# Two-layer trunk: differential attention with pooling, then MLA with gated delta rule

A Trainium2 kernel in Tile, and a series of changes to it. Each change is traced through the code, then its result is given.

Activations are kept transposed and split into `F32R` high and low parts, and `mm3` adds three matmuls into one PSUM bank to recover near-fp32 products. The even layer projects both token halves, builds rotary tables and runs attention and pooling; the odd layer runs `mla_qkv`, `gate_proj`, `gdn_prep`, `gdn_solve` and `gdn_half`, passing intermediate tiles through DRAM scratch such as `qkv`, `gsc`, `gates` and `cat`. PSUM is cut into five tags of one or two banks each, and SBUF tiles share slots by tag and `bufs`. Generators interleave the stages, and the framework derives the waits that the data needs from the reads and writes of each tile. Token norms are applied late: projections stay unscaled until `rrow`, `rrow1`, `rstd` or `hrstd` multiplies them.

## The inputs

The reference program's inputs, by name, type and shape:

~~~text
x: float32 [1, 1024, 1024]
p: float32 [2, 1, 1024, 256]
positions: int32 [1, 1024]
norm_g: float32 [2, 1024]
ple_w_gate: float32 [2, 1024, 1024]
ple_w_proj: float32 [2, 256, 1024]
ev_w_in: float32 [1, 1024, 3584]
ev_pool_w: float32 [1, 4, 64, 64]
ev_pool_scale: float32 [1, 256]
ev_q_norm: float32 [1, 64]
ev_k_norm: float32 [1, 64]
ev_lambda: float32 [1, 4, 64]
ev_subln: float32 [1, 128]
ev_w_out: float32 [1, 1024, 1024]
od_w_in: float32 [1, 1024, 3016]
od_q_a_norm: float32 [1, 256]
od_w_uq: float32 [1, 256, 768]
od_kv_a_norm: float32 [1, 128]
od_w_ukv: float32 [1, 128, 1024]
od_q_norm: float32 [1, 192]
od_k_norm: float32 [1, 192]
od_conv_w: float32 [1, 4, 1536]
od_a_log: float32 [1, 4]
od_dt_bias: float32 [1, 4]
od_o_norm: float32 [1, 128]
od_w_out: float32 [1, 1024, 1024]
~~~

## The kernel

This version passes the check below. Parts that the changes do not touch are left out, as marked.

~~~python
import math
from contextlib import ExitStack
import numpy as np
import concourse.bass as bass
import concourse.tile as tile
from concourse import mybir
from concourse._compat import with_exitstack
F32 = mybir.dt.float32
F32R = mybir.dt.float32r
I32 = mybir.dt.int32
AF = mybir.ActivationFunctionType
ALU = mybir.AluOpType
AX = mybir.AxisListType
PSUM = bass.MemoryType.PSUM
DRAM = bass.MemoryType.DRAM
EPS = 1e-6
NEG = -1e30
P = 128
T_ = 1024
D = 1024
NT = T_ // P
KC = D // P
C_ID, C_MASK, C_ONE, C_LE, C_GT, C_INVF, C_ICNT, C_IW = 0, 128, 640, 768, 896, 1024, 1064, 1096
C_END = 1098
LAM_INIT = 0.8 - 0.6 * math.exp(0.0)
BANKS = dict(acc=2, s=2, tr=1, o=1, x=2)
WINDOWS = (2, 4, 8, 16)
ROOT = (8.0 / 3) ** 4
# ... lines 29 to 46 left out
def trunk_kernel(ctx, tc, a, out, layers=2):
    nc = tc.nc
    v, s, g, pe, dma = nc.vector, nc.scalar, nc.gpsimd, nc.tensor, nc.sync
    cp = ctx.enter_context(tc.tile_pool(name="const", bufs=1))
    wp = ctx.enter_context(tc.tile_pool(name="weights", bufs=9))
    pp = ctx.enter_context(tc.tile_pool(name="psum", bufs=2, space=PSUM))
    dp = ctx.enter_context(tc.tile_pool(name="scratch", bufs=1, space=DRAM))
    uid = [0]
    pools = {}
    def nm(p):
        uid[0] += 1
        return f"{p}{uid[0]}"
    def open_pool(name, side="left"):
        st = ExitStack()
        p = st.enter_context(tc.tile_pool(name=name, bufs=1, side=side, reuse_waits="tile"))
        return st, p
    def T(tag, bufs, shape=(512,), dt=F32, pool=None, parts=P):
        return (pool or pools["y"]).tile([parts, *shape], dt, tag=tag, bufs=bufs, name=nm(tag))
    def S(tag, n, bufs=4):
        return pools["sm"].tile([P, n], F32, tag="s_" + tag, bufs=bufs, name=nm(tag))
    def bank(tag):
        return pp.tile([P, 512], F32, tag=tag, bufs=BANKS[tag], name=nm(tag))
    def xt():
        return T("x", 32, dt=F32R, pool=pools["x"])
    cst = cp.tile([P, C_END], F32, name="cst")
    ident = cst[:, C_ID:C_ID + P]
    ones = cst[:, C_ONE:C_ONE + P]
    LE, GT = cst[:, C_LE:C_LE + P], cst[:, C_GT:C_GT + P]
    def vec(pool, name, ap, n):
        t = pool.tile([P, n], F32, name=name)
        dma.dma_start(t, ap)
        return t
    def row(pool, name, ap, n):
        t = pool.tile([P, n], F32, name=name)
        dma.dma_start(t, ap.partition_broadcast(P))
        return t
    def rsqrt(x, n, tag):
        y, t = S(tag + "y", n), S("newton", 16, 2)[:, 0:n]
        v.tensor_scalar(y.bitcast(I32), x.bitcast(I32), -0.5, 1597463007.0, ALU.mult, ALU.add)
        for c in (1.0, 9.0 / 64):
            v.tensor_tensor(out=t, in0=y, in1=y, op=ALU.mult)
            v.scalar_tensor_tensor(out=t, in0=t, scalar=c, in1=x, op0=ALU.mult, op1=ALU.mult)
            v.scalar_tensor_tensor(out=t, in0=t, scalar=-10.0 / 3, in1=t, op0=ALU.add, op1=ALU.mult)
            v.scalar_tensor_tensor(out=y, in0=t, scalar=5.0, in1=y, op0=ALU.add, op1=ALU.mult)
        return y
    def mean_rsqrt(ss, n, width, tag):
        m = S(tag + "m", n, 2)
        v.tensor_scalar(m, ss, ROOT / width, ROOT * EPS, ALU.mult, ALU.add)
        return rsqrt(m, n, tag)
    def copy(i, out_, in_):
        if i % 2 == 0:
            s.copy(out_, in_)
        else:
            v.tensor_copy(out_, in_)
    def split(hi, lo, src, scale=None):
        if scale is None:
            s.copy(hi, src)
            v.tensor_tensor(out=lo, in0=src, in1=hi.bitcast(F32), op=ALU.subtract)
        else:
            s.activation(hi, src, AF.Identity, scale=scale)
            v.scalar_tensor_tensor(out=lo, in0=src, scalar=scale, in1=hi.bitcast(F32),
                                   op0=ALU.mult, op1=ALU.subtract)
    def mm3(ps, lh, ll, rh, rl, first, last):
        pe.matmul(ps, lh, rh, start=first, stop=False)
        pe.matmul(ps, lh, rl, start=False, stop=False)
        pe.matmul(ps, ll, rh, start=False, stop=last)
    def stage(src):
        raw = wp.tile([P, 512], F32, tag="raw", bufs=4, name=nm("raw"))
        dma.dma_start(raw, src)
        return raw
    def wload(ap, c0, n, nk=KC, row=0):
        res = []
        for k in range(row, row + nk):
            raw = wp.tile([P, 512], F32, tag="raw", bufs=4, name=nm("raw"))[:, :n]
            hi = wp.tile([P, 512], F32R, tag="hi", name=nm("wh"))[:, :n]
            lo = wp.tile([P, 512], F32R, tag="lo", name=nm("wl"))[:, :n]
            dma.dma_start(raw, ap[k * P:(k + 1) * P, c0:c0 + n])
            split(hi, lo, raw)
            res.append((hi, lo))
        return res
    def proj_tok(act, w, t, n, ps):
        h, c = divmod(t, 4)
        sl = slice(c * P, c * P + P)
        for k in range(len(w)):
            xh, xl = act[k][h]
            mm3(ps[:, :n], xh[:, sl], xl[:, sl], w[k][0][:, :n], w[k][1][:, :n], k == 0, k == len(w) - 1)
    def proj_T(act, w, j, h, ps, order=None):
        sl = slice(j * P, j * P + P)
        ks = order or list(range(len(w)))
        for i, k in enumerate(ks):
            xh, xl = act[k][h]
            mm3(ps, w[k][0][:, sl], w[k][1][:, sl], xh, xl, i == 0, i == len(ks) - 1)
    def token_rstd(sums):
        ps = bank("o")
        for c in range(4):
            pe.matmul(ps[:, c:c + 1], sums[:, c * P:(c + 1) * P], ones[:, 0:1], start=True, stop=True)
        return mean_rsqrt(ps[:, 0:4], 4, D, "tok")
    def token_row(dst, cols, dg):
        v.tensor_tensor(out=dg.rearrange("p (c d) -> p c d", c=4), in0=ident.unsqueeze(1).to_broadcast([P, 4, P]),
                        in1=cols.unsqueeze(2).to_broadcast([P, 4, P]), op=ALU.mult)
        ps = bank("o")
        pe.matmul(ps, ones, dg, start=True, stop=True)
        s.copy(dst, ps)
    def rope_tables(pool, lo, n, tmp, tab=None):
        ct, st = [(tab or pool.tile)([P, NT, 2 * n], F32, name=nm(i)) for i in ("cos", "sin")]
        acc = st.rearrange("p t n -> p (t n)")[:, 0:NT * n]
        fr = ct.rearrange("p t n -> p (t n)")[:, 0:NT * n]
        ang, part, ti = tmp(F32), tmp(F32), tmp(I32)
        for t in range(NT):
            v.tensor_scalar(ang[:, t * n:(t + 1) * n], cst[:, C_INVF + lo:C_INVF + lo + n], posf[:, t:t + 1], None, ALU.mult)
        for i in range(3):
            if i < 2:
                v.tensor_scalar(part.bitcast(I32), ang.bitcast(I32), -65536, None, ALU.bitwise_and)
                v.tensor_tensor(out=ang, in0=ang, in1=part, op=ALU.subtract)
                src = part
            else:
                src = ang
            for c, cj in enumerate(TURN_PARTS):
                v.tensor_scalar(ti, src, cj, None, ALU.mult)
                v.scalar_tensor_tensor(out=fr, in0=src, scalar=cj, in1=ti, op0=ALU.mult, op1=ALU.subtract)
                if i == 0 and c == 0:
                    v.tensor_copy(acc, fr)
                else:
                    v.tensor_tensor(out=acc, in0=acc, in1=fr, op=ALU.add)
        tab = []
        for shift, t in ((0.0, ang), (0.25, part)):
            v.tensor_scalar(t, acc, shift, None, ALU.add)
            v.tensor_copy(ti, t)
            v.tensor_tensor(out=t, in0=t, in1=ti, op=ALU.subtract)
            v.tensor_scalar(t, t, 0.4999999, -0.4999999, ALU.min, ALU.max)
            s.activation(t, t, AF.Sin, scale=2.0 * math.pi)
            tab.append(t.rearrange("p (t f) -> p t f", f=n))
        for half in range(2):
            g.tensor_copy(ct[:, :, half * n:(half + 1) * n], tab[1])
        g.tensor_scalar(st[:, :, 0:n], tab[0], -1.0, None, ALU.mult)
        g.tensor_copy(st[:, :, n:2 * n], tab[0])
        return ct, st
    def rope(eng, x, tmp, ct, st, groups, n):
        nt = x.shape[1]
        def tb(t, lo, hi):
            return t[:, :, lo:hi].unsqueeze(2).to_broadcast([P, nt, groups, hi - lo])
        eng.tensor_tensor(out=tmp[:, :, :, 0:n], in0=x[:, :, :, n:2 * n], in1=tb(st, 0, n), op=ALU.mult)
        eng.tensor_tensor(out=tmp[:, :, :, n:2 * n], in0=x[:, :, :, 0:n], in1=tb(st, n, 2 * n), op=ALU.mult)
        eng.tensor_tensor(out=x, in0=x, in1=tb(ct, 0, 2 * n), op=ALU.mult)
        eng.tensor_tensor(out=x, in0=x, in1=tmp, op=ALU.add)
    def softmax_rows(mms, w, scale, m):
        pm = T(f"p{m}", PBUFS[m], (PW[0],))
        prev = -NEG
# ... lines 195 to 206 left out
        return pm, sums
    def attend(pm, nblk, vals, ps, banks=("tr",)):
        def product(c, pt):
            for blk in range(4 * c, min(4 * c + 4, nblk)):
                pe.matmul(ps, pt[:, (blk % 4) * P:(blk % 4 + 1) * P], vals(blk), start=blk == 0, stop=blk == nblk - 1)
# ... lines 212 to 223 left out
    def scratch(n):
        return [[dp.tile([P, 512], F32, name=f"{n}_{k}_{h}") for h in range(2)] for k in range(KC)]
# ... lines 226 to 228 left out
    rstd = [cp.tile([P, NT], F32, name=f"rstd{i}") for i in range(2)]
    hrstd = [cp.tile([P, NT], F32, name=f"hrstd{i}") for i in range(2)]
    def set_rstd(layer, h, r):
        v.tensor_copy(rstd[layer][:, 4 * h:4 * h + 4], r)
        v.tensor_scalar(hrstd[layer][:, 4 * h:4 * h + 4], r, 0.5, None, ALU.mult)
# ... lines 234 to 236 left out
    PW, PBUFS = [T_ + 16], {0: 2, 1: 1}
    dma.dma_start(ident, a["cst"][:, C_ID:C_ID + P])
    rows, posi = T("rt", 1, (P,)), T("th", 2, (P,), I32)[0:NT]
    v.memset(rows[0:64], 0.0)
    dma.dma_start(rows[32:48], a["norm_g"].rearrange("l (c p) -> (l c) p", p=P))
    dma.dma_start(posi, a["positions"].rearrange("b (t p) -> (b t) p", p=P))
    v.tensor_copy(rows[0:NT], posi)
    npos = cp.tile([P, 48], F32, name="npos")
    ps = bank("tr")
    pe.transpose(ps[:, 0:64], rows[0:64], ident[0:64, 0:64])
    v.tensor_copy(npos, ps[:, 0:48])
    posf, ng = npos[:, 0:NT], npos[:, 32:48]
    hn = [[None, None] for _ in range(KC)]
    rrow = [T("g", 3) for _ in range(2)]
    slots = [[t[:, i, :] for t in [T("K", 4, (2, 512)) for _ in range(4)] for i in range(2)],
             [T("v", 4) for _ in range(4)] + [t[:, 512 * i:512 * i + 512] for t in [T("p0", 2, (PW[0],)) for _ in range(2)] for i in range(2)]]
    def load_x(h, k, sums):
        raw = slots[h][k]
        dma.dma_start(raw, a["xT"][k * P:(k + 1) * P, h * 512:(h + 1) * 512])
        hi, lo = xt(), xt()
        split(hi, lo, raw, ng[:, k:k + 1])
        hn[k][h] = (hi, lo)
        if k == 0:
            s.activation(sums, raw, AF.Square)
        else:
            sq = T("z", 2)
            s.activation(sq, raw, AF.Square)
            g.tensor_tensor(out=sums, in0=sums, in1=sq, op=ALU.add)
    def finish_x(h, sums):
        set_rstd(0, h, token_rstd(sums))
        token_row(rrow[h], rstd[0][:, 4 * h:4 * h + 4], T("sq", 3))
    L = T_ + 16
    px = [T("p1", 1, (PW[0],)), T("Q", 3, (4, 512)).rearrange("p b d -> p (b d)")[:, 0:L]]
    pg = T("Q", 3, (4, 512))
    pg = [pg[:, i, :] for i in range(4)]
    def pool_in(ps, j, h):
        if j < 2:
            v.tensor_tensor(out=px[j][:, 16 + 512 * h:528 + 512 * h], in0=ps, in1=rrow[h], op=ALU.mult)
            return
        ag, th = pg[2 * (j - 2) + h], T("z", 2)
        v.tensor_tensor(out=ag, in0=ps, in1=rrow[h], op=ALU.mult)
        s.activation(th, ag, AF.Tanh, scale=0.5)
        v.scalar_tensor_tensor(out=ag, in0=th, scalar=1.0, in1=ag, op0=ALU.add, op1=ALU.mult)
    sums = [T("o", 2) for _ in range(2)]
    first, w_pool = [bank(n) for n in ("acc", "acc", "s", "s")], []
    for k in range(KC):
        load_x(0, k, sums[0])
        w_pool += wload(a["ev_w_in"], 0, 512, row=k, nk=1)
        for j in range(4):
            q = slice(j * P, j * P + P)
            mm3(first[j], w_pool[k][0][:, q], w_pool[k][1][:, q], *hn[k][0], k == 0, k == KC - 1)
        if k == 1:
            dma.dma_start(cst[:, C_INVF:C_END], a["cst"][:, C_INVF:C_END])
            rtmp = T("g", 3, (3, 64))
            rtmp = [rtmp[:, i, :] for i in range(3)]
            cos0, sin0 = rope_tables(yp, 0, 8, lambda dt: rtmp.pop().bitcast(dt),
                                     lambda shape, dt, name: T("pt", 2, shape[1:], dt))
    second = [bank(n) for n in ("x", "x", "tr")]
    dma.dma_start(cst[:, P:C_INVF], a["cst"][:, P:C_INVF])
    for k in range(KC):
        load_x(1, k, sums[1])
        for j in range(3):
            q = slice(j * P, j * P + P)
            mm3(second[j], w_pool[k][0][:, q], w_pool[k][1][:, q], *hn[k][1], k == 0, k == KC - 1)
        if k == 2:
            finish_x(0, sums[0])
        if k > 3:
            pool_in(first[k - 4], k - 4, 0)
    finish_x(1, sums[1])
    second.append(bank("acc"))
    proj_T(hn, w_pool, 3, 1, second[3])
    for j in range(4):
        pool_in(second[j], j, 1)
    lvt = T("o", 2)[:, 0:256]
    dma.dma_start(lvt, a["ev_lambda"].rearrange("o a b -> (o a b)").partition_broadcast(P))
    neglam = yp.tile([P, 1], F32, name="neglam")
    ld, le = S("ld", 2), S("le", 2)
    for i in range(2):
        v.tensor_tensor_reduce(out=lvt[:, 128 * i:128 * i + 64], in0=lvt[:, 128 * i:128 * i + 64],
                               in1=lvt[:, 128 * i + 64:128 * i + 128], scale=1.0, scalar=0.0,
                               op0=ALU.mult, op1=ALU.add, accum_out=ld[:, i:i + 1])
    s.activation(le, ld, AF.Exp)
    v.scalar_tensor_tensor(out=neglam, in0=le[:, 1:2], scalar=-LAM_INIT, in1=le[:, 0:1], op0=ALU.add, op1=ALU.subtract)
    grow = yp.tile([P, 2, 16], F32, name="grow")
    gcol = yp.tile([P, 2], F32, name="gcol")
    v.memset(gcol, 1.0)
    cosq, sinq = [[yp.tile([P, NT, 16], F32, name=nm(n)) for _ in range(2)] for n in ("cosq", "sinq")]
    for j, n in enumerate(("ev_q_norm", "ev_k_norm")):
        dma.dma_start(grow[:, j, :], a[n].rearrange("o d -> (o d)")[0:16].partition_broadcast(P))
        for lo in (0, 64):
            dma.dma_start(gcol[lo + 16:lo + 64, j:j + 1], a[n].rearrange("o d -> d o")[16:64])
        for tab, src, sw in ((cosq, cos0, 0), (sinq, sin0, 8)):
            for half in (0, 8):
                o = half ^ sw
                g.tensor_tensor(out=tab[j][:, :, half:half + 8], in0=src[:, :, half:half + 8],
                                in1=grow[:, j:j + 1, o:o + 8].to_broadcast([P, NT, 8]), op=ALU.mult)
    subln = vec(yp, "subln", a["ev_subln"].rearrange("o d -> d o"), 1)
    v.tensor_scalar(subln, subln, 1.0 - LAM_INIT, None, ALU.mult)
    pscale = vec(yp, "pscale", a["ev_pool_scale"].rearrange("o (b p) -> p (o b)", p=P), 2)
    v.tensor_scalar(pscale, pscale, 0.5, None, ALU.mult)
    pw = yp.tile([P, 2, P], F32, name="pw")
# ... lines 338 to 341 left out
    def even_pool(b):
        x, s2, s4 = px[b], T("p0", 2, (L,)), T("p0", 2, (L,))
        def shift_add(dst, src, sh, lo):
            g.tensor_tensor(out=dst[lo:P, sh:L], in0=src[lo:P, sh:L], in1=src[lo:P, 0:L - sh], op=ALU.add)
            g.memset(dst[lo:P, 0:sh], 0.0)
# ... lines 347 to 363 left out
    def even_proj(hd, st):
# ... lines 365 to 396 left out
        def transposes(h):
            Q, K = T("Q", 3, (4, 512), F32R), T("K", 4, (2, 512), F32R)
# ... lines 399 to 427 left out
    def even_attn(hd, st):
        o, ss, fac, prob = [None] * 2, [None] * 2, {}, {}
        def scores(i):
# ... lines 431 to 436 left out
            for m in range(2):
                def mms(cc, n, ps, m=m):
                    q, k = st["Q"][h], st["K"][cc]
                    pe.matmul(ps[:, 0:n], q[:, m, qs], k[:, m, 0:n], start=True, stop=False)
                    pe.matmul(ps[:, 0:n], q[:, 2 + m, qs], k[:, m, 0:n], start=False, stop=True)
# ... lines 442 to 464 left out
        def finish(h):
            tr = bank("tr")
            for c in range(4):
                qs = slice(c * P, c * P + P)
                pe.transpose(tr[:, qs], o[h][:, qs], ident)
            ct = T("sq", 3)
            s.activation(ct, tr, AF.Identity, scale=subln)
            dma.dma_start(cat[0][2 + hd][h], ct)
# ... lines 473 to 500 left out
    def fresh():
        return dict(Q=[], K=[], V=[], G=[])
    def step(*gens):
        for it in gens:
            next(it, None)
# ... lines 506 to 530 left out
        def load_cat(h):
            for k in order:
                hi, lo = xt(), xt()
                split(hi, lo, stage(cat[layer][k][h]))
                ca[k][h] = (hi, lo)
# ... lines 536 to 587 left out
    def dram_blocks(ap):
        return [[ap[k * P:(k + 1) * P, h * 512:(h + 1) * 512] for h in range(2)] for k in range(KC)]
# ... lines 590 to 592 left out
    def tables():
        tab1.extend(rope_tables(gp, 8, 32, lambda dt: T("u" if dt == I32 else "th", 2, dt=dt)[:, 0:256]))
# ... lines 595 to 600 left out
    H = 4
# ... lines 602 to 606 left out
    def dscr(n, shape=(512,)):
        return dp.tile([P, *shape], F32, name=n)
# ... lines 609 to 611 left out
    xinv = dscr("xinv", (1024,))
    def c3(t):
        return t.rearrange("p (c d) -> p c d", c=4)
    def bc(cols):
        return cols.unsqueeze(2).to_broadcast([P, 4, P])
    latg = ip.tile([P, 384], F32, name="latg")
    dma.dma_start(latg[:, 0:256], a["od_q_a_norm"].rearrange("o d -> (o d)").partition_broadcast(P))
    dma.dma_start(latg[:, 256:384], a["od_kv_a_norm"].rearrange("o d -> (o d)").partition_broadcast(P))
    kr = ip.tile([P, NT, 64], F32, name="kr")
    sskr = ip.tile([P, NT], F32, name="sskr")
    dba = ip.tile([P, NT, 8], F32, name="dba")
    gq = row(ip, "gq", a["od_q_norm"].rearrange("o d -> (o d)"), 192)
    gk = row(ip, "gk", a["od_k_norm"].rearrange("o d -> (o d)"), 192)
    cw = ip.tile([P, 12, 4], F32, name="cw")
# ... lines 626 to 630 left out
    rrow1 = [ip.tile([P, 512], F32, name=f"rrow1_{h}") for h in range(2)]
    la = [[None, None] for _ in range(3)]
    def latent(w, h):
# ... lines 634 to 636 left out
        for c in range(4):
# ... lines 638 to 651 left out
            r = rsqrt(m, 2, "lat")
            for i, q in ((0, slice(0, 256)), (1, slice(256, 384))):
                v.scalar_tensor_tensor(out=z[:, q], in0=z[:, q], scalar=r[:, i:i + 1], in1=latg[:, q], op0=ALU.mult, op1=ALU.mult)
            tr = bank("tr")
            for k in range(3):
                pe.transpose(tr[:, k * P:(k + 1) * P], z[:, k * P:(k + 1) * P], ident)
            for k in range(3):
                hi, lo = la[k][h]
                split(hi[:, cc], lo[:, cc], tr[:, k * P:(k + 1) * P])
        token_row(rrow1[h], rstd[1][:, 4 * h:4 * h + 4], T("nx", 2, (1024,), pool=bp)[:, 0:512])
    def latent_weights():
        his = [T(n, 3, dt=F32R) for n in ("cq", "ck", "cv") for _ in range(2)]
        los = [T("sp", 4, dt=F32R) for _ in range(4)] + [T("nx", 2, (1024,), F32R, pool=bp) for _ in range(2)]
        res = []
        for hp in range(2):
            for ap, k, c0, n in ((a["od_w_uq"], 0, 384 * hp, 384), (a["od_w_uq"], 1, 384 * hp, 384), (a["od_w_ukv"], 0, 512 * hp, 512)):
                raw = wp.tile([P, 512], F32, tag="raw", bufs=4, name=nm("raw"))[:, :n]
                dma.dma_start(raw, ap[k * P:(k + 1) * P, c0:c0 + n])
                hi, lo = his[len(res)][:, 0:n], los[len(res)][:, 0:n]
                split(hi, lo, raw)
                res.append((hi, lo))
        return [(res[0:2], res[2:3]), (res[3:5], res[5:6])]
    def mla_qkv(we, h):
        for c in range(4):
            t = 4 * h + c
            for hp in range(2):
                wq, wk = we[hp]
                pq, pk = bank("s"), bank("x")
                proj_tok(la[0:2], wq, t, 384, pq)
                proj_tok(la[2:3], wk, t, 512, pk)
                ss, sq = S("qss", 4), T("sqj", 1, (192,))
                for j in range(2):
                    s.activation(sq, pq[:, 192 * j:192 * j + 192], AF.Square, accum_out=ss[:, j:j + 1])
                    s.activation(sq[:, 0:P], pk[:, P * j:P * j + P], AF.Square, accum_out=ss[:, 2 + j:3 + j])
                v.tensor_scalar(ss[:, 2:4], ss[:, 2:4], sskr[:, t:t + 1], None, ALU.add)
                r = mean_rsqrt(ss, 4, 192, "mla")
                zz = T("zz", 2, (2, 640))
                for j in range(2):
                    v.scalar_tensor_tensor(out=zz[:, j, 0:192], in0=pq[:, 192 * j:192 * j + 192], scalar=r[:, j:j + 1], in1=gq,
                                           op0=ALU.mult, op1=ALU.mult)
                    v.scalar_tensor_tensor(out=zz[:, j, 256:384], in0=pk[:, P * j:P * j + P], scalar=r[:, 2 + j:3 + j],
                                           in1=gk[:, 0:P], op0=ALU.mult, op1=ALU.mult)
                s.copy(zz[:, :, 512:640], pk[:, 256:512].rearrange("p (j d) -> p j d", j=2))
                rt = T("rt", 2, (2, 2, 64))
                x, a0, a1 = zz[:, :, 128:192], rt[:, 0], rt[:, 1]
                def tb(tab, lo, hi):
                    return tab[:, t:t + 1, lo:hi].to_broadcast([P, 2, hi - lo])
                def twice(y):
                    return y.unsqueeze(2).to_broadcast([P, 2, 2, 64])
                g.tensor_tensor(out=a0[:, :, 0:32], in0=x[:, :, 32:64], in1=tb(sin1, 0, 32), op=ALU.mult)
                g.tensor_tensor(out=a0[:, :, 32:64], in0=x[:, :, 0:32], in1=tb(sin1, 32, 64), op=ALU.mult)
                g.tensor_tensor(out=a1, in0=x, in1=tb(cos1, 0, 64), op=ALU.mult)
                g.tensor_tensor(out=zz[:, :, 128:256].rearrange("p j (u d) -> p j u d", u=2), in0=twice(a1), in1=twice(a0), op=ALU.add)
                g.tensor_tensor(out=a0, in0=kr[:, t:t + 1, :].to_broadcast([P, 2, 64]),
                                in1=r[:, 2:4].unsqueeze(2).to_broadcast([P, 2, 64]), op=ALU.mult)
                g.tensor_copy(zz[:, :, 384:512].rearrange("p j (u d) -> p j u d", u=2), twice(a0))
                dma.dma_start(qkv[h][:, c, 2 * hp:2 * hp + 2, :], zz)
                yield
    beta, gd = gp.tile([P, H, NT], F32, name="beta"), gp.tile([P, H, NT], F32, name="gd")
    egc, egr, egl = [gp.tile([P, H * NT], F32, name=n) for n in ("egc", "egr", "egl")]
    qscale = gp.tile([P, H * NT], F32, name="qscale")
    def decay():
        db = dba[:, :, 0:4].rearrange("p t h -> p h t")
        da = dba[:, :, 4:8].rearrange("p t h -> p h t")
        xs, e, den, s2, ser = [ip.tile([P, H, NT], F32, name=f"g_{n}") for n in ("x", "e", "den", "s2", "ser")]
        s.activation(beta, db, AF.Tanh, scale=0.5)
        v.tensor_scalar(beta, beta, 0.5, 0.5, ALU.mult, ALU.add)
        v.tensor_tensor(out=xs, in0=da, in1=dtb.unsqueeze(2).to_broadcast([P, H, NT]), op=ALU.add)
        v.tensor_scalar(e, xs, -1.0, None, ALU.mult)
        v.tensor_tensor(out=e, in0=e, in1=xs, op=ALU.min)
        s.activation(e, e, AF.Exp)
        v.tensor_scalar(den, e, 2.0, None, ALU.add)
        v.reciprocal(den, den)
        v.tensor_tensor(out=e, in0=e, in1=den, op=ALU.mult)
        v.tensor_tensor(out=s2, in0=e, in1=e, op=ALU.mult)
        v.memset(ser, 1.0 / 19)
        for n in range(17, 0, -2):
            v.tensor_tensor(out=ser, in0=ser, in1=s2, op=ALU.mult)
            v.tensor_scalar(ser, ser, 1.0 / n, None, ALU.add)
        v.scalar_tensor_tensor(out=ser, in0=ser, scalar=2.0, in1=e, op0=ALU.mult, op1=ALU.mult)
        v.scalar_tensor_tensor(out=ser, in0=xs, scalar=0.0, in1=ser, op0=ALU.max, op1=ALU.add)
        ea = S("ea", 4)
        s.activation(ea, alog, AF.Exp)
        v.tensor_scalar(ea, ea, -1.0, None, ALU.mult)
        v.tensor_tensor(out=gd, in0=ser, in1=ea.unsqueeze(2).to_broadcast([P, H, NT]), op=ALU.mult)
        for m, dst in ((LE, egc), (GT, egr), (ones, egl)):
            ps = bank("o")
            pe.matmul(ps[:, 0:32], m, gd.rearrange("p h t -> p (h t)"), start=True, stop=True)
            s.activation(dst, ps[:, 0:32], AF.Exp)
    def conv_half(w, zps, outs, hd, h):
        for j in range(3):
            b = 3 * hd + j
            if h == 0:
                zps.append(T("z4", 3, (T_ + 4,)))
                g.memset(zps[j][:, 0:3], 0.0)
            zp = zps[j]
            ps = bank("acc")
            proj_T(hn1, w, j, h, ps)
            v.tensor_tensor(out=zp[:, 3 + 512 * h:515 + 512 * h], in0=ps, in1=rrow1[h], op=ALU.mult)
            o, th = T(("cq", "ck", "cv")[j], 3), T("gz", 2, pool=bp)
            s.activation(o, zp[:, 512 * h:512 * h + 512], AF.Identity, scale=cw[:, b, 0:1])
            for tap in range(1, 4):
                v.scalar_tensor_tensor(out=o, in0=zp[:, 512 * h + tap:512 * h + tap + 512], scalar=cw[:, b, tap:tap + 1],
                                       in1=o, op0=ALU.mult, op1=ALU.add)
            s.activation(th, o, AF.Tanh, scale=0.5)
            v.scalar_tensor_tensor(out=o, in0=th, scalar=1.0, in1=o, op0=ALU.add, op1=ALU.mult)
            outs.append(o)
            if j == 0:
                dma.dma_start(gsc["q"][hd][h], o)
            yield
    def gate_proj(i):
        w = wload(w_in, 456 + 1536 + 512 * i, 512)
        for t in range(NT):
            ps = bank("acc")
            proj_tok(hn1, w, t, 512, ps)
            th = T("gz", 2, pool=bp)
            s.activation(th, ps, AF.Tanh, scale=hrstd[1][:, t:t + 1])
            v.scalar_tensor_tensor(out=th, in0=th, scalar=1.0, in1=ps, op0=ALU.add, op1=ALU.mult)
            dma.dma_start(gates[i][t // 4][:, t % 4, :], th)
            yield
    def gdn_prep(hd, h, q, k, vT):
        cs = slice(hd * NT + 4 * h, hd * NT + 4 * h + 4)
        bh = beta[:, hd, 4 * h:4 * h + 4]
        kt, qt, m = bank("x"), bank("x"), S("gm", 8)
        for i, (dst, src) in enumerate(((kt, k), (qt, q))):
            for c in range(4):
                pe.transpose(dst[:, c * P:(c + 1) * P], src[:, c * P:(c + 1) * P], ident)
            for c in range(4):
                s.activation(T("sqj", 1, (192,))[:, 0:P], dst[:, c * P:(c + 1) * P], AF.Square, accum_out=m[:, 4 * i + c:4 * i + c + 1])
        gg = T("w4", 3, (T_,))
        gs, ge = gg[:, 0:512], gg[:, 512:1024]
        g.tensor_tensor(out=c3(gs), in0=GT.unsqueeze(1).to_broadcast([P, 4, P]), in1=bc(gd[:, hd, 4 * h:4 * h + 4]), op=ALU.mult)
        ps = bank("x")
        for c in range(4):
            pe.matmul(ps[:, c * P:(c + 1) * P], gs[:, c * P:(c + 1) * P], LE, start=True, stop=True)
        s.activation(ge, ps, AF.Exp)
        for dst, cmp in ((gs, ALU.is_gt), (ge, ALU.is_ge)):
            g.affine_select(out=c3(dst), in_=c3(ge), pattern=[[0, 4], [1, P]], compare_op=cmp, fill=0.0, base=0,
                            channel_multiplier=-1)
        v.tensor_scalar(m, m, ROOT, 4 * ROOT * EPS, ALU.mult, ALU.add)
        r = rsqrt(m, 8, "gdn")
        rk = r[:, 0:4]
        w0, w2, hn_ = [S(n, 4) for n in ("gw0", "gw2", "ghn")]
        v.tensor_tensor(out=w0, in0=rk, in1=rk, op=ALU.mult)
        v.tensor_tensor(out=w0, in0=w0, in1=bh, op=ALU.mult)
        v.tensor_tensor(out=w2, in0=w0, in1=egr[:, cs], op=ALU.mult)
        v.scalar_tensor_tensor(out=hn_, in0=m[:, 0:4], scalar=0.5 / ROOT, in1=rk, op0=ALU.mult, op1=ALU.mult)
        v.tensor_scalar(qscale[:, cs], r[:, 4:8], 128.0 ** -0.5, None, ALU.mult)
        yield
        kw, kd, vb, QK, L = [T("sp", 4) for _ in range(5)]
        for dst, col, n in ((kw, egc[:, cs], "kw"), (kd, w2, "kd")):
            v.tensor_tensor(out=c3(dst), in0=c3(kt), in1=bc(col), op=ALU.mult)
            dma.dma_start(gsc[n][hd][h], dst)
        tr = bank("x")
        for c in range(4):
            pe.transpose(tr[:, c * P:(c + 1) * P], vT[:, c * P:(c + 1) * P], ident)
        v.tensor_tensor(out=c3(vb), in0=c3(tr), in1=bc(hn_), op=ALU.mult)
        dma.dma_start(gsc["vb"][hd][h], vb)
        yield
        for n, dst, mul, gam in (("L", L, k, gs), ("QK", QK, q, ge)):
            ps = bank("x")
            for c in range(4):
                cc = slice(c * P, c * P + P)
                pe.matmul(ps[:, cc], k[:, cc], mul[:, cc], start=True, stop=True)
            for c in range(4):
                cc = slice(c * P, c * P + P)
                v.scalar_tensor_tensor(out=dst[:, cc], in0=ps[:, cc], scalar=w0[:, c:c + 1], in1=gam[:, cc],
                                       op0=ALU.mult, op1=ALU.mult)
            dma.dma_start(gsc[n][hd][h], dst)
        block_load(nt, hd, h)
        yield
    def block_rows(hd, h, b):
        p = 16 * (2 * hd + h) + 4 * b
        return slice(p, p + 4)
    def block_load(N, hd, h):
        for b in range(4):
            q = slice(32 * b, 32 * b + 32)
            dma.dma_start(N[block_rows(hd, h, b)].rearrange("c (j i) -> c j i", j=32),
                          c3(gsc["L"][hd][h])[q, :, q].rearrange("j c i -> c j i"))
    def block_solve(nt):
        xf = T("nx", 2, (1024,), pool=bp)
        N, X = [t.rearrange("p (j i) -> p j i", j=32) for t in (nt, xf)]
# ... lines 834 to 842 left out
        dma.dma_start(xinv, xf)
    def G(tag, bufs, shape=(512,)):
        return T(tag, bufs, shape, pool=pools["scan"])
    def gdn_solve(hd, h):
        L, U = G("L", 2), G("U", 2)
        U3, L3 = c3(U), c3(L)
        g.memset(U, 0.0)
        dma.dma_start(L, gsc["L"][hd][h])
        for b in range(4):
            q = slice(32 * b, 32 * b + 32)
            dma.dma_start(U3[q, :, q], xinv[block_rows(hd, h, b)].rearrange("c (j i) -> j c i", j=32))
        vb, kw = G("vb", 4), G("kw", 4)
        dma.dma_start(vb, gsc["vb"][hd][h])
        dma.dma_start(kw, gsc["kw"][hd][h])
        wk = G("wk", 2, (768,))
        UT3 = c3(wk[0:64, 0:256])
        UB = c3(wk[64:96, 0:128])
        W, W2 = wk[:, 256:384], wk[:, 512:768]
        g.memset(wk[0:64, 0:256], 0.0)
        for c in range(4):
            v.transpose(UT3[0:32, c, 0:32], U3[0:32, c, 0:32])
            v.transpose(UT3[32:64, c, 32:64], U3[32:64, c, 32:64])
            v.transpose(UB[:, c, :], U3[64:96, c, 64:96])
        ps = bank("acc")
        for c in range(4):
            ws = slice(32 * c, 32 * c + 32)
            pe.matmul(ps[32:64, ws], L3[0:32, c, 32:64], UT3[0:32, c, 0:32], start=True, stop=True)
            pe.matmul(ps[96:128, ws], L3[64:96, c, 96:128], UB[:, c, :], start=True, stop=True)
        v.tensor_copy(W[32:64], ps[32:64, 0:P])
        v.tensor_copy(W[96:128], ps[96:128, 0:P])
        px = bank("acc")
        for c in range(4):
            ws = slice(32 * c, 32 * c + 32)
            pe.matmul(px[0:32, ws], W[32:64, ws], U3[32:64, c, 32:64], start=True, stop=True)
            pe.matmul(px[64:96, ws], W[96:128, ws], U3[96:128, c, 96:128], start=True, stop=True)
            pe.matmul(px[32:64, ws], U3[32:64, c, 32:64], W[32:64, ws], start=True, stop=True)
        px3 = px[:, 0:P].rearrange("p (c d) -> p c d", c=4)
        v.tensor_scalar(U3[0:32, :, 32:64], px3[0:32], -1.0, None, ALU.mult)
        v.tensor_scalar(U3[64:96, :, 96:128], px3[64:96], -1.0, None, ALU.mult)
        v.tensor_scalar(UT3[32:64, :, 0:32], px3[32:64], -1.0, None, ALU.mult)
        ps = bank("acc")
        for c in range(4):
            pe.matmul(ps[64:128, 64 * c:64 * c + 64], L3[0:64, c, 64:128], UT3[:, c, :], start=True, stop=True)
        v.tensor_copy(W2[64:128], ps[64:128, 0:256])
        px = bank("acc")
        for c in range(4):
            ws = slice(64 * c, 64 * c + 64)
            pe.matmul(px[0:64, ws], W2[64:128, ws], U3[64:128, c, 64:128], start=True, stop=True)
        v.tensor_scalar(U3[0:64, :, 64:128], c3(px[0:64, 0:256]), -1.0, None, ALU.mult)
        for t, is_l in ((vb, False), (kw, True)):
            ps = bank("acc")
            for c in range(4):
                cc = slice(c * P, c * P + P)
                lh, rh = (t, U) if is_l else (U, t)
                pe.matmul(ps[:, cc], lh[:, cc], rh[:, cc], start=True, stop=True)
            s.copy(t, ps)
        return vb, kw
    state = [None] * H
    def gdn_load(pair, h, st):
        for hd in pair:
            vb, kw = gdn_solve(hd, h)
            kd, QK, q = G("kd", 3), G("QK", 3), G("q", 3)
            for t, src in ((kd, gsc["kd"][hd][h]), (QK, gsc["QK"][hd][h]), (q, gsc["q"][hd][h])):
                dma.dma_start(t, src)
            st[hd] = (vb, kw, kd, QK, q)
            yield
    def gdn_half(pair, h, st):
        for hd in pair:
            st[hd] = (*st[hd], G("od", 2))
        for c in range(4):
            yield
            cc = slice(c * P, c * P + P)
            for hd in pair:
                vb, kw, kd, QK, q, od = st[hd]
# ... lines 917 to 920 left out
                if Sm is None:
                    vn = vb[:, cc]
                else:
                    pe.matmul(p1[:, 0:P], kw[:, cc], Sm, start=True, stop=True)
                    pe.matmul(p1[:, P:2 * P], q[:, cc], Sm, start=True, stop=True)
                    vn, t1 = G("vn", 2, (P,)), G("t1", 2, (P,))
                    v.tensor_tensor(out=vn, in0=vb[:, cc], in1=p1[:, 0:P], op=ALU.subtract)
                    s.activation(t1, p1[:, P:2 * P], AF.Identity, scale=egc[:, n:n + 1])
                pe.matmul(p2[:, P:2 * P], kd[:, cc], vn, start=True, stop=True)
                pe.matmul(p2[:, 0:P], QK[:, cc], vn, start=True, stop=True)
                S2 = G(f"S{hd % 2}", 2, (P,))
                if Sm is None:
                    v.tensor_copy(S2, p2[:, P:2 * P])
                    s.copy(od[:, cc], p2[:, 0:P])
                else:
                    v.scalar_tensor_tensor(out=S2, in0=Sm, scalar=egl[:, n:n + 1], in1=p2[:, P:2 * P], op0=ALU.mult, op1=ALU.add)
                    v.tensor_tensor(out=od[:, cc], in0=t1, in1=p2[:, 0:P], op=ALU.add)
                state[hd] = S2
        yield
        for hd in pair:
            od = st[hd][-1]
            qs = qscale[:, hd * NT + 4 * h:hd * NT + 4 * h + 4]
            gt_ = G("gt", 2)
            dma.dma_start(c3(gt_), gates[1][h][:, :, hd * P:(hd + 1) * P])
            sq = G("ct", 2)
            s.activation(sq, od, AF.Square)
            ss, m = S("sss", 4), S("sm", 4)
            v.tensor_reduce(out=ss, in_=c3(sq), axis=AX.X, op=ALU.add)
            v.tensor_tensor(out=m, in0=qs, in1=qs, op=ALU.mult)
            v.tensor_tensor(out=m, in0=m, in1=ss, op=ALU.mult)
            r = mean_rsqrt(m, 4, 128, "sn")
            v.tensor_tensor(out=r, in0=r, in1=qs, op=ALU.mult)
            v.tensor_tensor(out=r, in0=r, in1=hrstd[1][:, 4 * h:4 * h + 4], op=ALU.mult)
            tr = bank("x")
            for c in range(4):
                cc = slice(c * P, c * P + P)
                v.scalar_tensor_tensor(out=od[:, cc], in0=od[:, cc], scalar=r[:, c:c + 1], in1=gt_[:, cc], op0=ALU.mult, op1=ALU.mult)
                pe.transpose(tr[:, cc], od[:, cc], ident)
            ct = G("ct", 2)
            s.activation(ct, tr, AF.Identity, scale=onorm)
            dma.dma_start(cat[1][4 + hd][h], ct)
    def mla_prep(hd, st, banks=("acc",)):
        nb = 0
        for h in range(2):
            zq, zk = T("zq", 2, (4, 256), pool=mp), T("zq", 2, (4, 256), pool=mp)
            Q, K, V = T("Q", 3, (3, 512), F32R, mp), T("K", 3, (4, 512), F32R, mp), T("V", 4, pool=mp)
            for n, t in (("Q", Q), ("K", K), ("V", V)):
                st[n].append(t)
            dma.dma_start(zk, qkv[h][:, :, hd, 256:512])
            dma.dma_start(zq, qkv[h][:, :, hd, 0:256])
            dma.dma_start(c3(V), qkv[h][:, :, hd, 512:640])
            yield
            for z, lo, dst, hb, lb, part in ((zk, 0, K, 2, 3, slice(0, P)), (zk, P, K, 0, 1, slice(0, P)),
                                             (zq, 0, Q, 1, 2, slice(0, P)), (zq, P, Q, 0, 0, slice(64, P))):
                ps = bank(banks[nb % len(banks)])
                nb += 1
# ... lines 977 to 981 left out
    def mla_attn(hd, st):
        gate, og, fac, prob = [None] * 2, [None] * 2, {}, {}
        def scores(i):
# ... lines 985 to 988 left out
            qs = slice(c * P, c * P + P)
            def mms(cc, n, ps):
                q, k = st["Q"][h], st["K"][cc]
                pe.matmul(ps[:, 0:n], q[:, 1, qs], k[:, 2, 0:n], start=True, stop=False)
                pe.matmul(ps[:, 0:n], q[:, 1, qs], k[:, 3, 0:n], start=False, stop=False)
                pe.matmul(ps[:, 0:n], q[:, 2, qs], k[:, 2, 0:n], start=False, stop=False)
                pe.matmul(ps[:, 0:n], q[:, 0, qs], k[:, 0, 0:n], start=False, stop=False)
                pe.matmul(ps[:, 0:n], q[:, 0, qs], k[:, 1, 0:n], start=False, stop=True)
# ... lines 997 to 1031 left out
    def both():
        for h in range(2):
            yield from mla_qkv(we, h)
# ... lines 1035 to 1051 left out
    fill = ple_proj(1, lambda: T("pT", 8, dt=F32R, pool=fp), lambda: wp.tile([P, 512], F32, tag="raw", bufs=4, name=nm("ple")))
# ... lines 1053 to 1062 left out
    def gdn():
        parts = [(pair, h, {}) for pair in ((0, 1), (2, 3)) for h in range(2)]
        yield from gdn_load(*parts[0])
        for n, part in enumerate(parts):
            ahead = gdn_load(*parts[n + 1]) if n < 3 else iter(())
            for i, _ in enumerate(gdn_half(*part)):
                if i in (1, 3):
                    step(ahead)
                yield
        sstack.close()
# ... lines 1073 to 1093 left out
def _turn_parts():
    import decimal
    decimal.getcontext().prec = 60
    x = 1 / (2 * decimal.Decimal("3.14159265358979323846264338327950288419716939937510582097494"))
    parts = []
    for _ in range(4):
        f = float(x)
        e = math.frexp(f)[1]
        q = math.floor(f * 2.0 ** (16 - e)) * 2.0 ** (e - 16)
        parts.append(q)
        x -= decimal.Decimal(q)
    return parts
TURN_PARTS = _turn_parts()
# ... lines 1107 to 1134 left out
def kernel(**inputs):
# ... lines 1136 to 1140 left out
    for name, arr in layout(inputs).items():
        arrays[f"in_{name}"] = arr
        args[name] = nc.dram_tensor(f"in_{name}", arr.shape, mybir.dt.from_np(arr.dtype), kind="ExternalInput").ap()
    out = nc.dram_tensor("out_T", (D, T_), F32, kind="ExternalOutput").ap()
# ... lines 1145 to 1149 left out
~~~

## The check

Each version is built for the chip and then run in the instruction-level simulator with its race detector on. The run must end, and the outputs must be finite and agree with the reference within bounds. A version can fail by a data race (a PSUM bank conflict among them), a semaphore race, a deadlock, NaN or inf, wrong values, a read of memory that it has not written, or a refusal by the build. The simulator fills memory that was never written with NaN and refuses most reads of bytes that still belong to an earlier tile. Tile gives a tile its slot at its first write; tiles of one tag take their slots in the order in which the code first writes them, while other ready work may be reordered; a deadlock over slots is found when the kernel is built.

## Change 1, to the kernel above

~~~diff
--- before.py
+++ after.py
@@ -285,14 +285,8 @@
         for j in range(4):
             q = slice(j * P, j * P + P)
             mm3(first[j], w_pool[k][0][:, q], w_pool[k][1][:, q], *hn[k][0], k == 0, k == KC - 1)
-        if k == 1:
-            dma.dma_start(cst[:, C_INVF:C_END], a["cst"][:, C_INVF:C_END])
-            rtmp = T("g", 3, (3, 64))
-            rtmp = [rtmp[:, i, :] for i in range(3)]
-            cos0, sin0 = rope_tables(yp, 0, 8, lambda dt: rtmp.pop().bitcast(dt),
-                                     lambda shape, dt, name: T("pt", 2, shape[1:], dt))
     second = [bank(n) for n in ("x", "x", "tr")]
-    dma.dma_start(cst[:, P:C_INVF], a["cst"][:, P:C_INVF])
+    dma.dma_start(cst[:, P:C_END], a["cst"][:, P:C_END])
     for k in range(KC):
         load_x(1, k, sums[1])
         for j in range(3):
@@ -307,6 +301,10 @@
     proj_T(hn, w_pool, 3, 1, second[3])
     for j in range(4):
         pool_in(second[j], j, 1)
+    rtmp = T("g", 3, (3, 64))
+    rtmp = [rtmp[:, i, :] for i in range(3)]
+    cos0, sin0 = rope_tables(yp, 0, 8, lambda dt: rtmp.pop().bitcast(dt),
+                             lambda shape, dt, name: T("pt", 2, shape[1:], dt))
     lvt = T("o", 2)[:, 0:256]
     dma.dma_start(lvt, a["ev_lambda"].rearrange("o a b -> (o a b)").partition_broadcast(P))
     neglam = yp.tile([P, 1], F32, name="neglam")
~~~

The change loads `cst[:, P:C_END]` in one DMA after the first loop over `k`, and moves the `rtmp` tile and the `rope_tables` call for `cos0` and `sin0` after the last `pool_in`. Two things are to be checked: whether every read of `cst[:, C_INVF:C_END]` follows that DMA, and whether `rtmp`, `cos0` and `sin0` get slots of tags `g` and `pt` without waiting on a later release.

`ident` is loaded alone as columns 0 to 127. The new DMA fills columns 128 to 1097, which hold the mask, `ones`, `LE`, `GT`, from 1024 the frequencies and, behind them, the columns of `C_ICNT` and `C_IW`. Before it stands the first loop over `k`, whose `load_x`, `wload` and `mm3` read no column of `cst`. `finish_x(0, sums[0])`, which reads `ones`, comes at `k == 2` of the second loop. The frequencies are read by `v.tensor_scalar(ang[:, t * n:(t + 1) * n], cst[:, C_INVF + lo:C_INVF + lo + n], ...)`, now further down. Both depend on the tile `cst` and wait for the DMA's completion.

Tag `g` has three slots. `token_row` first writes `rrow[0]` in `finish_x(0, ...)` and `rrow[1]` in `finish_x(1, ...)`; `rtmp` is the third tile, first written as `ang`, and takes the third slot. Tag `pt` has two slots, and `ct` and `st` take one each. The products into `cosq` and `sinq` read them afterwards and write tiles of `yp`, so nothing here waits on a later release.

Verdict: it passes the check.

Result: the version passed the check.

## Change 2, to the kernel above

~~~diff
--- before.py
+++ after.py
@@ -764,9 +764,10 @@
         for t in range(NT):
             ps = bank("acc")
             proj_tok(hn1, w, t, 512, ps)
-            th = T("gz", 2, pool=bp)
+            th, z = T("gz", 2, pool=bp), wp.tile([P, 512], F32, tag="raw", bufs=4, name=nm("gate"))
             s.activation(th, ps, AF.Tanh, scale=hrstd[1][:, t:t + 1])
-            v.scalar_tensor_tensor(out=th, in0=th, scalar=1.0, in1=ps, op0=ALU.add, op1=ALU.mult)
+            s.activation(z, ps, AF.Identity, scale=hrstd[1][:, t:t + 1])
+            v.scalar_tensor_tensor(out=th, in0=th, scalar=1.0, in1=z, op0=ALU.add, op1=ALU.mult)
             dma.dma_start(gates[i][t // 4][:, t % 4, :], th)
             yield
     def gdn_prep(hd, h, q, k, vT):
@@ -868,8 +869,8 @@
             ws = slice(32 * c, 32 * c + 32)
             pe.matmul(ps[32:64, ws], L3[0:32, c, 32:64], UT3[0:32, c, 0:32], start=True, stop=True)
             pe.matmul(ps[96:128, ws], L3[64:96, c, 96:128], UB[:, c, :], start=True, stop=True)
-        v.tensor_copy(W[32:64], ps[32:64, 0:P])
-        v.tensor_copy(W[96:128], ps[96:128, 0:P])
+        s.copy(W[32:64], ps[32:64, 0:P])
+        s.copy(W[96:128], ps[96:128, 0:P])
         px = bank("acc")
         for c in range(4):
             ws = slice(32 * c, 32 * c + 32)
~~~

The change has `gate_proj` scale `ps` by `hrstd[1]` into a new tile `z` of tag `raw` before the gate product, and moves two copies into `W` to the scalar engine. Two things are to be checked: whether each new `z` gets one of the four `raw` slots without a cyclic wait, and whether the factor `hrstd[1]` enters each value read from `gates` exactly once up to `cat[1]`.

`z` is written by `s.activation(z, ps, AF.Identity, ...)` and read once, by the `v.scalar_tensor_tensor` two lines below the first activation, all before the trip's `yield`. That reader needs `th`, which already has its `gz` slot, and no further `raw` tile. A `z` therefore gives its slot back inside its own trip and holds no cycle closed.

`set_rstd` makes `hrstd[1]` half of `rstd[1]`. The gate wanted is `hrstd * ps * (1 + tanh(hrstd * ps))`. `z` is `hrstd * ps`, so `th` now leaves for `gates` as that whole product, with the factor in it.

`gdn_half` loads it from `gates[1]` into `gt_`. There `r` comes from `mean_rsqrt(m, 4, 128, "sn")`, is multiplied by `qs`, and then by `hrstd[1][:, 4 * h:4 * h + 4]`. The last product, `od` times `r` times `gt_`, thus carries `hrstd[1]` twice. No normalisation follows before `dma.dma_start(cat[1][4 + hd][h], ct)`, so every token of these heads is off by its own `hrstd[1]`, and the values are wrong.

Verdict: it gives wrong values.

Result: the version gave wrong values.

~~~text
output 0 (1, 1024, 1024): relative error 5.414e-01 (under 2e-2 is asked for); farthest at (0, 89, 971): 9.747300148010254 for 85.37796020507812
~~~

## Change 3, on top of change 1

~~~diff
--- before.py
+++ after.py
@@ -261,7 +261,7 @@
         else:
             sq = T("z", 2)
             s.activation(sq, raw, AF.Square)
-            g.tensor_tensor(out=sums, in0=sums, in1=sq, op=ALU.add)
+            v.tensor_tensor(out=sums, in0=sums, in1=sq, op=ALU.add)
     def finish_x(h, sums):
         set_rstd(0, h, token_rstd(sums))
         token_row(rrow[h], rstd[0][:, 4 * h:4 * h + 4], T("sq", 3))
@@ -672,17 +672,21 @@
     def mla_qkv(we, h):
         for c in range(4):
             t = 4 * h + c
+            ss, sq, pqk = S("qss", 8), T("sqj", 1, (192,)), []
             for hp in range(2):
                 wq, wk = we[hp]
-                pq, pk = bank("s"), bank("x")
+                pq, pk = [bank(n) for n in (("s", "x"), ("s", "x"), ("tr", "o"))[(2 * t + hp) % 3]]
+                pqk.append((pq, pk))
                 proj_tok(la[0:2], wq, t, 384, pq)
                 proj_tok(la[2:3], wk, t, 512, pk)
-                ss, sq = S("qss", 4), T("sqj", 1, (192,))
                 for j in range(2):
-                    s.activation(sq, pq[:, 192 * j:192 * j + 192], AF.Square, accum_out=ss[:, j:j + 1])
-                    s.activation(sq[:, 0:P], pk[:, P * j:P * j + P], AF.Square, accum_out=ss[:, 2 + j:3 + j])
-                v.tensor_scalar(ss[:, 2:4], ss[:, 2:4], sskr[:, t:t + 1], None, ALU.add)
-                r = mean_rsqrt(ss, 4, 192, "mla")
+                    n = 4 * hp + j
+                    s.activation(sq, pq[:, 192 * j:192 * j + 192], AF.Square, accum_out=ss[:, n:n + 1])
+                    s.activation(sq[:, 0:P], pk[:, P * j:P * j + P], AF.Square, accum_out=ss[:, n + 2:n + 3])
+                v.tensor_scalar(ss[:, 4 * hp + 2:4 * hp + 4], ss[:, 4 * hp + 2:4 * hp + 4], sskr[:, t:t + 1], None, ALU.add)
+            rr = mean_rsqrt(ss, 8, 192, "mla")
+            for hp in range(2):
+                (pq, pk), r = pqk[hp], rr[:, 4 * hp:4 * hp + 4]
                 zz = T("zz", 2, (2, 640))
                 for j in range(2):
                     v.scalar_tensor_tensor(out=zz[:, j, 0:192], in0=pq[:, 192 * j:192 * j + 192], scalar=r[:, j:j + 1], in1=gq,
@@ -708,6 +712,9 @@
     beta, gd = gp.tile([P, H, NT], F32, name="beta"), gp.tile([P, H, NT], F32, name="gd")
     egc, egr, egl = [gp.tile([P, H * NT], F32, name=n) for n in ("egc", "egr", "egl")]
     qscale = gp.tile([P, H * NT], F32, name="qscale")
+    gdp = [gp.tile([P, H, NT], F32R, name=n) for n in ("gdh", "gdl")]
+    GTr = ip.tile([P, P], F32R, name="GTr")
+    s.copy(GTr, GT)
     def decay():
         db = dba[:, :, 0:4].rearrange("p t h -> p h t")
         da = dba[:, :, 4:8].rearrange("p t h -> p h t")
@@ -736,6 +743,7 @@
             ps = bank("o")
             pe.matmul(ps[:, 0:32], m, gd.rearrange("p h t -> p (h t)"), start=True, stop=True)
             s.activation(dst, ps[:, 0:32], AF.Exp)
+        split(*gdp, gd)
     def conv_half(w, zps, outs, hd, h):
         for j in range(3):
             b = 3 * hd + j
@@ -866,8 +874,8 @@
             ws = slice(32 * c, 32 * c + 32)
             pe.matmul(ps[32:64, ws], L3[0:32, c, 32:64], UT3[0:32, c, 0:32], start=True, stop=True)
             pe.matmul(ps[96:128, ws], L3[64:96, c, 96:128], UB[:, c, :], start=True, stop=True)
-        v.tensor_copy(W[32:64], ps[32:64, 0:P])
-        v.tensor_copy(W[96:128], ps[96:128, 0:P])
+        s.copy(W[32:64], ps[32:64, 0:P])
+        s.copy(W[96:128], ps[96:128, 0:P])
         px = bank("acc")
         for c in range(4):
             ws = slice(32 * c, 32 * c + 32)
~~~

The change makes `mla_qkv` compute both head pairs' statistics with one `mean_rsqrt` over rotating banks, adds `gdp` and `GTr`, and moves the `sums` addition and the `W` copies to other engines. Two things are to be checked: whether `pq` and `pk` held across a `yield` leave every other user of their banks able to proceed, and whether each slice of `rr` matches its pair's columns of `ss`.

By `(2 * t + hp) % 3`, trip `t` = 0 takes `s`,`x` twice, `t` = 1 takes `tr`,`o` then `s`,`x`, and `t` = 2 takes `s`,`x` then `tr`,`o`. `BANKS` gives `s` and `x` two banks and `tr` and `o` one, so no trip asks for more than exist. All eight `AF.Square` activations and `rr` stand before the first `yield`; only the pair of `hp` = 1 is held across it. Its remaining readers write `zz` and need `rr` and one of two `zz` slots, which the DMA into `qkv` frees. None of these needs a PSUM bank, so they can be issued while another user waits, and that user then gets the bank. `latent`, `token_row` and `decay`, which also use `tr` or `o`, read their bank with no `yield` in between, so they hold none while `mla_qkv` waits.

With `n = 4 * hp + j`, query sums go to columns `4 * hp` and `4 * hp + 1`, key sums to the next two, and `sskr` is added to those two. `rr` is elementwise over 8 columns, inside the 16 of `newton`. `rr[:, 4 * hp:4 * hp + 4]` is therefore the right pair. The moved addition and copies compute the same values, and `gdp` and `GTr` feed no printed reader outside `split`.

Verdict: it passes the check.

Result: the version passed the check.

## Change 4, on top of change 3

~~~diff
--- before.py
+++ after.py
@@ -784,12 +784,14 @@
                 pe.transpose(dst[:, c * P:(c + 1) * P], src[:, c * P:(c + 1) * P], ident)
             for c in range(4):
                 s.activation(T("sqj", 1, (192,))[:, 0:P], dst[:, c * P:(c + 1) * P], AF.Square, accum_out=m[:, 4 * i + c:4 * i + c + 1])
+        gg, ps = T("w4", 3, (T_,), F32R), bank("x")
+        for i, part in enumerate(gdp):
+            gi = gg[:, 512 * i:512 * i + 512]
+            g.tensor_tensor(out=c3(gi), in0=LE.unsqueeze(1).to_broadcast([P, 4, P]),
+                            in1=bc(part[:, hd, 4 * h:4 * h + 4].bitcast(F32)), op=ALU.mult)
+            pe.matmul(ps, GTr, gi, start=i == 0, stop=i == 1)
         gg = T("w4", 3, (T_,))
         gs, ge = gg[:, 0:512], gg[:, 512:1024]
-        g.tensor_tensor(out=c3(gs), in0=GT.unsqueeze(1).to_broadcast([P, 4, P]), in1=bc(gd[:, hd, 4 * h:4 * h + 4]), op=ALU.mult)
-        ps = bank("x")
-        for c in range(4):
-            pe.matmul(ps[:, c * P:(c + 1) * P], gs[:, c * P:(c + 1) * P], LE, start=True, stop=True)
         s.activation(ge, ps, AF.Exp)
         for dst, cmp in ((gs, ALU.is_gt), (ge, ALU.is_ge)):
             g.affine_select(out=c3(dst), in_=c3(ge), pattern=[[0, 4], [1, P]], compare_op=cmp, fill=0.0, base=0,
@@ -874,8 +876,8 @@
             ws = slice(32 * c, 32 * c + 32)
             pe.matmul(ps[32:64, ws], L3[0:32, c, 32:64], UT3[0:32, c, 0:32], start=True, stop=True)
             pe.matmul(ps[96:128, ws], L3[64:96, c, 96:128], UB[:, c, :], start=True, stop=True)
-        s.copy(W[32:64], ps[32:64, 0:P])
-        s.copy(W[96:128], ps[96:128, 0:P])
+        v.tensor_copy(W[32:64], ps[32:64, 0:P])
+        v.tensor_copy(W[96:128], ps[96:128, 0:P])
         px = bank("acc")
         for c in range(4):
             ws = slice(32 * c, 32 * c + 32)
~~~

The change computes the exponent in `gdn_prep` from two F32R matmuls of `GTr` with `LE` scaled by the parts of `gdp`, and returns the `W` copies to the vector engine. Two things are to be checked: whether the two matmuls into `ps` sum to the product that the four replaced matmuls gave, and whether both `gg` tiles can get slots of tag `w4`.

The replaced matmuls gave, at row i and column j of block c, the sum over p of `GT[p,i]`, `gd[p,c]` and `LE[p,j]`. In the new form `gi` holds `LE[p,j]` times a part of `gd[p,c]`, and `GTr`, a copy of `GT`, is the stationary operand, so each matmul gives that same sum for one part. `split(*gdp, gd)` makes the second part `gd` minus the first, so the parts add to `gd` to near fp32. The first matmul has `start=True` and covers all 512 columns of the bank; the second covers them with `start=False`. The Trainium skill's PSUM page states that the later one then adds where the first wrote. `ps` is the replaced product.

Tag `w4` has three slots and a call uses two. The first `gg` is read only by the two matmuls. The second is first written by `s.activation(ge, ps, AF.Exp)`, after them, and `gs` is filled from `ge` by `g.affine_select`. Its last readers, the products into `L` and `QK`, need no `w4` tile, and it is the one `w4` tile that a call holds across a `yield`, so two calls fit in the three slots even when interleaved. The `W` copies move the same bytes.

Verdict: it passes the check.

Result: the version passed the check.

## Change 5, on top of change 3

~~~diff
--- before.py
+++ after.py
@@ -784,12 +784,14 @@
                 pe.transpose(dst[:, c * P:(c + 1) * P], src[:, c * P:(c + 1) * P], ident)
             for c in range(4):
                 s.activation(T("sqj", 1, (192,))[:, 0:P], dst[:, c * P:(c + 1) * P], AF.Square, accum_out=m[:, 4 * i + c:4 * i + c + 1])
+        gg, ps = T("w4", 3, (T_,), F32R), bank("x")
+        for i, part in enumerate(gdp):
+            gi = gg[:, 512 * i:512 * i + 512]
+            g.tensor_tensor(out=c3(gi), in0=LE.unsqueeze(1).to_broadcast([P, 4, P]),
+                            in1=bc(part[:, hd, 4 * h:4 * h + 4].bitcast(F32)), op=ALU.mult)
+            pe.matmul(ps, GTr, gi, start=i == 0, stop=i == 1)
         gg = T("w4", 3, (T_,))
         gs, ge = gg[:, 0:512], gg[:, 512:1024]
-        g.tensor_tensor(out=c3(gs), in0=GT.unsqueeze(1).to_broadcast([P, 4, P]), in1=bc(gd[:, hd, 4 * h:4 * h + 4]), op=ALU.mult)
-        ps = bank("x")
-        for c in range(4):
-            pe.matmul(ps[:, c * P:(c + 1) * P], gs[:, c * P:(c + 1) * P], LE, start=True, stop=True)
         s.activation(ge, ps, AF.Exp)
         for dst, cmp in ((gs, ALU.is_gt), (ge, ALU.is_ge)):
             g.affine_select(out=c3(dst), in_=c3(ge), pattern=[[0, 4], [1, P]], compare_op=cmp, fill=0.0, base=0,
@@ -874,8 +876,8 @@
             ws = slice(32 * c, 32 * c + 32)
             pe.matmul(ps[32:64, ws], L3[0:32, c, 32:64], UT3[0:32, c, 0:32], start=True, stop=True)
             pe.matmul(ps[96:128, ws], L3[64:96, c, 96:128], UB[:, c, :], start=True, stop=True)
-        s.copy(W[32:64], ps[32:64, 0:P])
-        s.copy(W[96:128], ps[96:128, 0:P])
+        v.tensor_copy(W[32:64], ps[32:64, 0:P])
+        v.tensor_copy(W[96:128], ps[96:128, 0:P])
         px = bank("acc")
         for c in range(4):
             ws = slice(32 * c, 32 * c + 32)
@@ -948,15 +950,14 @@
             qs = qscale[:, hd * NT + 4 * h:hd * NT + 4 * h + 4]
             gt_ = G("gt", 2)
             dma.dma_start(c3(gt_), gates[1][h][:, :, hd * P:(hd + 1) * P])
-            sq = G("ct", 2)
-            s.activation(sq, od, AF.Square)
             ss, m = S("sss", 4), S("sm", 4)
-            v.tensor_reduce(out=ss, in_=c3(sq), axis=AX.X, op=ALU.add)
+            for c in range(4):
+                cc = slice(c * P, c * P + P)
+                s.activation(G("t1", 2, (P,)), od[:, cc], AF.Square, accum_out=ss[:, c:c + 1])
             v.tensor_tensor(out=m, in0=qs, in1=qs, op=ALU.mult)
             v.tensor_tensor(out=m, in0=m, in1=ss, op=ALU.mult)
             r = mean_rsqrt(m, 4, 128, "sn")
             v.tensor_tensor(out=r, in0=r, in1=qs, op=ALU.mult)
-            v.tensor_tensor(out=r, in0=r, in1=hrstd[1][:, 4 * h:4 * h + 4], op=ALU.mult)
             tr = bank("x")
             for c in range(4):
                 cc = slice(c * P, c * P + P)
~~~

The change forms the exponent from `GTr` and `gdp`, returns the `W` copies to the vector engine, sums squares of `od` through `accum_out`, and drops the multiplication of `r` by `hrstd[1]`. Two things are to be checked: whether the gate read into `gt_` carries the factor `hrstd[1]` exactly once in the result, and whether `ss` holds each block's sum while `t1` slots rotate.

In the version it starts from, `gate_proj` writes `th` by `s.activation(th, ps, AF.Tanh, scale=hrstd[1][:, t:t + 1])` and then `v.scalar_tensor_tensor(out=th, in0=th, scalar=1.0, in1=ps, ...)`. What goes to `gates[1]` is `ps * (1 + tanh(hrstd * ps))`: the factor stands inside the tanh only, and the outer `ps` is unscaled. The gate wanted is `hrstd` times that. The line on `r` in `gdn_half` supplied the missing factor, and the change removes it while `gate_proj` stays untouched.

Each `accum_out=ss[:, c:c + 1]` has its own column, and the squares in a `t1` tile are read by nobody, so the two slots of `t1` rotate freely and `ss` holds four correct sums. `r` is then the normaliser times `qs`, with no `hrstd[1]`.

The product of `od`, `r` and `gt_` therefore carries the outer factor zero times. Each token goes to `cat[1][4 + hd][h]` divided by its `hrstd[1]`, that is, scaled by `2 / rstd`, and the output is wrong.

Verdict: it gives wrong values.

Result: the version gave wrong values.

~~~text
output 0 (1, 1024, 1024): relative error 1.746e+01 (under 2e-2 is asked for); farthest at (0, 987, 908): 3369.548828125 for 98.43123626708984
~~~
